# A change to a kernel

A Trainium2 kernel in raw Bass for eight cores. Each change is traced through the code before it is run; then its result is given, and at the end why.

## The inputs

From the reference program:

~~~python
D_MODEL = 4096
BATCH = 1
SEQ = 256
DEPTH = 2
CHUNK = 64
N_META = 16
EPS = 1e-6
NEG_INF = -1e30
A_HEADS = 32
A_KV_HEADS = 4
HEAD_DIM = 64
A_WIDTH = A_HEADS * HEAD_DIM
KV_WIDTH = A_KV_HEADS * HEAD_DIM
WINDOW = 128
WINDOW_CHUNKS = WINDOW // CHUNK
POOL_WINDOWS = (2, 4, 8, 16)
B_GROUPS = len(POOL_WINDOWS)
B_WIDTH = D_MODEL - A_WIDTH
B_GROUP_WIDTH = B_WIDTH // B_GROUPS
C_WIDTH = D_MODEL
CONV_WIDTH = 31
REL_BUCKETS = 32
REL_MAX_DIST = 128
N_EVEN = (DEPTH + 1) // 2
N_ODD = DEPTH // 2
AB_IN = A_WIDTH + 2 * KV_WIDTH + A_WIDTH + B_WIDTH + B_WIDTH
AB_SPLITS = (A_WIDTH, A_WIDTH + KV_WIDTH, A_WIDTH + 2 * KV_WIDTH,
             2 * A_WIDTH + 2 * KV_WIDTH, 2 * A_WIDTH + 2 * KV_WIDTH + B_WIDTH)
C_IN = 3 * C_WIDTH
kernel_name = "hybrid_swa_pool_conformer_trunk"
_drawn_inputs = setup_inputs
def setup_inputs(seed: int = 0) -> dict:
    key = jax.random.key(seed)
    ks = jax.random.split(key, 20)
    f32 = jnp.float32
    nrm = lambda k, shape, s: jax.random.normal(k, shape, f32) * s
    return {
        "x": nrm(ks[0], (BATCH, SEQ, D_MODEL), 1.0),
        "meta_tokens": nrm(ks[1], (N_META, D_MODEL), 1.0),
        "norm_g": 1.0 + nrm(ks[2], (DEPTH, D_MODEL), 0.02),
        "final_norm_g": 1.0 + nrm(ks[3], (D_MODEL,), 0.02),
        "rel_bias": nrm(ks[4], (REL_BUCKETS, A_HEADS), 0.5),
        "w_in_ab": nrm(ks[5], (N_EVEN, D_MODEL, AB_IN), D_MODEL ** -0.5),
        "attn_sinks": nrm(ks[6], (N_EVEN, A_HEADS), 0.5),
        "w_pool": nrm(ks[7], (N_EVEN, B_GROUPS, B_GROUP_WIDTH, B_GROUP_WIDTH), B_GROUP_WIDTH ** -0.5),
        "pool_scale": 1.0 + nrm(ks[8], (N_EVEN, B_WIDTH), 0.05),
        "w_out_ab": nrm(ks[9], (N_EVEN, A_WIDTH + B_WIDTH, D_MODEL), (A_WIDTH + B_WIDTH) ** -0.5),
        "w_in_c": nrm(ks[10], (N_ODD, D_MODEL, C_IN), D_MODEL ** -0.5),
        "dw_w": nrm(ks[11], (N_ODD, CONV_WIDTH, C_WIDTH), CONV_WIDTH ** -0.5),
        "dw_b": nrm(ks[12], (N_ODD, C_WIDTH), 0.02),
        "ln_g": 1.0 + nrm(ks[13], (N_ODD, C_WIDTH), 0.02),
        "ln_b": nrm(ks[14], (N_ODD, C_WIDTH), 0.02),
        "w_out_c": nrm(ks[15], (N_ODD, C_WIDTH, D_MODEL), C_WIDTH ** -0.5),
    }
def setup_inputs(seed=0):
    import zlib
    import numpy as np
    out = dict(_drawn_inputs(seed))
    spreads = {}
    factors = {'norm_g': 3.877,
     'final_norm_g': 8.048,
     'attn_sinks': 64.0,
     'pool_scale': 3.112,
     'dw_b': 4.754,
     'ln_g': 38.569,
     'ln_b': 37.122}
    for name, (base, spread) in spreads.items():
        noise = np.random.default_rng([zlib.crc32(name.encode()), seed]).standard_normal(out[name].shape)
        drawn = base * np.exp(spread * noise) if base else spread * noise
        out[name] = __import__('jax').numpy.asarray(drawn.astype(out[name].dtype))
    for name, factor in factors.items():
        out[name] = (out[name] * factor).astype(out[name].dtype)
    return out
~~~

## The kernel

This version passes the check below. Parts that the changes do not touch are left out, as marked.

~~~python
from contextlib import ExitStack
import math
import numpy as np
import concourse.bass as bass
from concourse import mybir
F32 = mybir.dt.float32
ALU = mybir.AluOpType
ACT = mybir.ActivationFunctionType
AX = mybir.AxisListType
P = 128
D = 4096
KB = D // P
META, SEQ, CHUNK = 16, 256, 64
HEADS, KV, HD = 32, 4, 64
SCALE = HD ** -0.5
TAPS = 31
POOL_W = (2, 4, 8, 16)
EPS = 1e-6
NEG = -1e30
CORES = 8
WORKERS = CORES // 2
NEW = SEQ // WORKERS
HOLD = 53
TG = 32
GROUPS = 3
OWN = GROUPS * TG
LEAD = 16
BAND = 3 * CHUNK
KEYS = BAND + META
OWN_AT = BAND - OWN
HN0 = OWN_AT - LEAD
HN = LEAD + OWN
SUMS = KEYS + GROUPS + 2
ROUNDS = 2 * GROUPS
HEADS_R = 4
PAIRS = 5
MORE = 5
ROW = 2
CH = 2048
STRIP = 512
STRIPS = CH // STRIP
UNITS = {"q": (1, 32), "kv": (1, 8), "ga": (1, 32), "gb": (1, 32), "u": (1, 32), "pool": (1, 4), "out0": (2, 32),
         "vg": (4, 32), "gc": (2, 32), "out1": (2, 32)}
STAGES = (("q", 0), ("ga", 0), ("gb", 0), ("u", 0), ("out0", 0), ("out0", 1), ("gc", 0),
          ("vg", 0), ("vg", 1), ("vg", 2), ("vg", 3), ("gc", 1), ("out1", 0), ("out1", 1))
NCH = {name: n for name, (_, n) in UNITS.items()}
CHUNKS = sum(k * n for k, n in UNITS.values())
POOL_AFTER = ("out0", 0, 7)
X_PARTS = ((0, 1), (1, 3)) + tuple((4 * g, 4) for g in range(1, 8))
X_BEFORE = {0: (0,), 1: (1,), 2: (2,), **{5 * g - 3 - (5 * g - 3) % 2: (g + 1,) for g in range(2, 8)}}
KV_AFTER = {("q", 0, 4 * j + 3): j for j in range(UNITS["kv"][1])}
COLS = {}
NCOL = 0
for _n, _k in (("g0", KB), ("mask", GROUPS * KEYS), ("inv", len(POOL_W) * OWN), ("sink", 2 * HEADS_R), ("g1", KB),
               ("lng", KB), ("lnb", KB), ("dwb", KB), ("pscale", KB // 2), ("dww", KB * TAPS)):
    COLS[_n] = NCOL
    NCOL += _k
EARLY = COLS["mask"]
MATS = ("ident", "same")
def streamed():
    order = []
    for name, k in STAGES:
        for j in range(NCH[name]):
            order.append((name, k, j))
            if (name, k, j) in KV_AFTER:
                order.append(("kv", 0, KV_AFTER[name, k, j]))
            if (name, k, j) == POOL_AFTER:
                order.extend(("pool", 0, i) for i in range(NCH["pool"]))
    return order
PLACE = {chunk: c for c, chunk in enumerate(streamed())}
def place(name, k, j):
    return PLACE[name, k, j]
def end(name, k):
    return place(name, k, NCH[name] - 1) + 1
POOL_FROM = place("gb", 0, 20)
ATTENDED = place("gb", 0, 22)
def loads():
    room = [[(0, CHUNKS)] for _ in range(PAIRS)] + [
        [(end("kv", 0), CHUNKS)],
        [(end("ga", 0), CHUNKS)],
        [(ATTENDED, CHUNKS)],
        [(end("kv", 0), end("pool", 0))],
        [(end("kv", 0), POOL_FROM), (end("pool", 0), end("gc", 0))]]
    free = [0] * len(room)
    out, slot, after = [], {}, {}
    c = 0
    while c < CHUNKS:
        open_ = {p: min(max(free[p], a) for a, b in spans if c + ROW <= b)
                 for p, spans in enumerate(room) if any(c + ROW <= b for _, b in spans)}
        pair = min(open_, key=lambda p: (open_[p], p))
        pairs = (pair,)
        n = ROW * len(pairs)
        after[c] = max(open_[p] for p in pairs)
        slot.update({c + i: ROW * pairs[0] + i for i in range(n)})
        out.extend([(c, 1), (c + 1, 1)] if c in (0, CHUNKS - 2) else [(c, n)])
        c += n
        for p in pairs:
            free[p] = c
    return out, slot, after
TRANSFERS, SLOT, USED_BEFORE = loads()
LANDED = {}
_count = [0] * ROW * (PAIRS + MORE)
for _c, _n in TRANSFERS:
    _count[SLOT[_c]] += 16
    LANDED.update({_c + _i: (SLOT[_c], _count[SLOT[_c]]) for _i in range(_n)})
def build(nc, works_in, wstream, xt, cols_in, bias_in, rows_in, mats_in, gf_in, out):
    with ExitStack() as ctx:
        def sb(name, shape):
            return ctx.enter_context(nc.sbuf_tensor(name, shape, F32))
        def sem(name):
            return ctx.enter_context(nc.semaphore(name))
        raw = sb("raw", [P, ROW * PAIRS, CH])
        cols = sb("cols", [P, NCOL])
        mats = sb("mats", [P, len(MATS), P])
        ones = sb("ones", [P, P])
# ... lines 116 to 129 left out
        def carver(store, size):
            at = 0
            def carve(n, start=None):
                nonlocal at
                at = (at if start is None else start) + n
                assert at <= size
                return store[:, at - n:at]
            return carve
        work = carver(sb("work", [P, 4 * KB * OWN]), 4 * KB * OWN)
        xT = work(KB * KEYS, 0).rearrange("p (k t) -> p k t", k=KB)
        sq = work(2 * 4 * KEYS).rearrange("p (s k t) -> p s k t", s=2, k=4)
        sq_sum = work(len(X_PARTS) * KEYS).rearrange("p (g t) -> p g t", g=len(X_PARTS))
        sq_all = work(2 * P)
        hp = work(2 * 4 * 4 * OWN, 4 * 2 * STRIP).rearrange("p (i f k t) -> p i f k t", i=2, f=4, k=4)
# ... lines 144 to 149 left out
        ycT = work(KB * NEW).rearrange("p (k t) -> p k t", k=KB)
        more_w = work(ROW * CH, 4 * 2 * STRIP + 2 * CH)
        more_h = work(ROW * CH, 0)
        more_p = work(ROW * CH)
        attn = carver(sb("attn", [P, 13952]), 13952)
        half = HEADS_R * KEYS
# ... lines 156 to 172 left out
        def bias_of(r, n):
            rows, first = (bias_first, 0) if r < 4 else (bias_last, 4)
            return rows[:, HEADS_R * (r - first):HEADS_R * (r - first + n), :]
        yT = attn(KB * OWN, 0).rearrange("p (k t) -> p k t", k=KB)
        yb = attn(GROUPS * STRIP).rearrange("p (g c) -> p g c", g=GROUPS)
        more_a = attn(2 * ROW * CH)
        junk = attn(STRIP)
        part = attn(4 * NEW).rearrange("p (i t) -> p i t", i=4)
# ... lines 181 to 186 left out
        sqc = [half.rearrange("p (k t) -> p k t", k=KB // 2)
               for half in (prod_store[:, 0:KB // 2 * NEW], attn(KB // 2 * NEW, 0))]
        rooms = [(0, raw[:, :, :].rearrange("p n w -> p (n w)")), (ROW * PAIRS, more_w), (ROW * (PAIRS + 1), more_a),
                 (ROW * (PAIRS + 3), more_h), (ROW * (PAIRS + 4), more_p)]
        def block_of(c, at, n):
            first, room = [r for r in rooms if r[0] <= SLOT[c]][-1]
            i = CH * (SLOT[c] - first) + at
            return room[:, i:i + n]
        ps = ctx.enter_context(nc.psum_tensor("ps", [P, 8, STRIP], F32))
        def col(name, i=0, n=1):
            return cols[:, COLS[name] + i:COLS[name] + i + n]
        def mat(name):
            return mats[:, MATS.index(name), :]
        def blocks(name, k0, n, t):
            return col(name, k0, n).unsqueeze(2).broadcast_to([P, n, t])
        raw_full = [sem(f"raw_full{s}") for s in range(ROW * (PAIRS + MORE))]
        chunks_used = sem("chunks_used")
        x_loaded = [sem(f"x_loaded{g}") for g in range(len(X_PARTS))]
        gain_in = sem("gain_loaded")
        cols_in_s = sem("columns_loaded")
        mats_in_s = sem("matrices_loaded")
# ... lines 208 to 220 left out
        hn_ready = sem("own_normalised")
        pooled = sem("pooled")
        q_copied = sem("q_copied")
        q_turned = sem("q_turned")
        qT_ready = sem("qT_ready")
        kT_ready = sem("kT_ready")
        vT_copied = sem("values_copied")
        v_turned = sem("values_turned")
        v_ready = sem("v_ready")
        s_done = sem("scores_done")
        s_out = sem("scores_out")
        nm_ready = sem("neg_max_ready")
        sd_ready = sem("sink_diff_ready")
        exp_done = sem("exp_done")
        p_turned = sem("probs_turned")
        pt_ready = sem("probs_t_ready")
        pv_done = sem("pv_done")
        ya_out = sem("attention_out")
        gate_a = sem("gate_a_ready")
        gate_b = sem("gate_b_ready")
        ya_ready = sem("ya_ready")
        yaT_ready = sem("yaT_ready")
        d_copied = sem("pooled_u_copied")
        d_turned = sem("pooled_u_turned")
        dT_ready = sem("pooled_u_t_ready")
        yb_ready = sem("yb_ready")
        ybT_ready = sem("ybT_ready")
        h_ready = sem("h_ready")
        h_squared = sem("h_squared")
        h1T_ready = sem("h1T_ready")
        rms1_mm = sem("rms1_summed")
        rms1_out = sem("rms1_added")
        rstd1_ready = sem("rstd1_ready")
        sig_done = sem("glu_sigmoid_ready")
        u_ready = sem("glu_ready")
        uT_ready = sem("glu_t_ready")
        conv_done = sem("conv_done")
        ln_mean_mm = sem("ln_mean_summed")
        parts_added = sem("ln_parts_added")
        centred = sem("ln_centred")
        squares_added = sem("ln_squares_added")
        ln_squared = sem("ln_squared")
        ln_var_mm = sem("ln_var_summed")
        ln_scaled = sem("ln_scaled")
        ln_silu = sem("ln_silu_ready")
        gate_c = sem("gate_c_ready")
        cT_ready = sem("gate_c_t_ready")
        yc_ready = sem("yc_ready")
        h2_squared = sem("h2_squared")
        h2_gained = sem("final_gain_applied")
        rms2_mm = sem("rms2_summed")
        rstd2_ready = sem("rstd2_ready")
        out_ready = [sem(f"out_ready{n}") for n in range(2)]
        out_done = sem("out_stored")
        dve_step = sem("dve_step")
        held = sem("held")
        block = ctx.enter_context(nc.Block())
        @block.sync
        def _(sp):
            with sp.If(sp.value_load(works_in, min_val=0, max_val=1) == 1):
                for c, n in TRANSFERS:
                    for part_ in X_BEFORE.get(c, ()):
                        k0, kn = X_PARTS[part_]
                        sp.dma_start(xT[:, k0:k0 + kn, :], xt[:, k0:k0 + kn, :]).then_inc(x_loaded[part_], 16)
                    if USED_BEFORE.get(c):
                        if SLOT[c] // ROW in (PAIRS, PAIRS + 3, PAIRS + 4):
                            sp.wait_ge(hn_ready, 4)
                        if SLOT[c] // ROW == PAIRS + 1:
                            sp.wait_ge(s_out, 4)
                        if SLOT[c] // ROW == PAIRS + 2:
                            sp.wait_ge(yaT_ready, GROUPS)
                        sp.wait_ge(chunks_used, USED_BEFORE[c])
                    sp.dma_start(block_of(c, 0, n * CH), wstream[:, c:c + n, :].rearrange("p n w -> p (n w)"))\
                        .then_inc(raw_full[SLOT[c]], 16)
                for g in range(2):
                    sp.wait_ge(out_ready[0], g + 1)
                    sp.dma_start(out[:, 0, g, :], o[:, 0, g, :]).then_inc(out_done, 16)
                sp.wait_ge(out_done, 64)
        @block.gpsimd
        def _(pool):
            with pool.If(pool.value_load(works_in, min_val=0, max_val=1) == 1):
                nc.gpsimd.memset(ones[:, :], 1.0).then_inc(ones_set, 1)
                nc.gpsimd.memset(sq_all[:, KEYS:], 1.0).then_inc(ones_set, 1)
                pool.wait_ge(bias_in_s, 32)
                pool.wait_ge(cols_in_s, 16)
                for g in range(GROUPS):
                    rows = bias_of(2 * g, 2)
                    nc.gpsimd.tensor_tensor(rows, rows,
                                            col("mask", KEYS * g, KEYS).unsqueeze(1).broadcast_to([P, 8, KEYS]),
                                            ALU.add).then_inc(bias_ready, 1)
        @block.tensor
        def _(pe):
            with pe.If(pe.value_load(works_in, min_val=0, max_val=1) == 1):
                def landed(c):
                    slot, count = LANDED[c]
                    pe.wait_ge(raw_full[slot], count)
                def unit(name, k, bank, stationary, groups, free=(), late=(), hooks=(), ready=(), onto=None):
                    hooks, ready = dict(hooks), dict(ready)
                    for j in range(NCH[name]):
                        for task in hooks.get(j, ()):
                            task()
                        if j == 0:
                            for s, n in free:
                                pe.wait_ge(s, n)
                            if onto is not None:
                                for i, g in enumerate(groups):
                                    nc.tensor.matmul(ps[:, bank + i, :], mat("ident"), onto(g), start=True, stop=False)
                        if j in ready:
                            pe.wait_ge(*ready[j])
                        c = place(name, k, j)
                        landed(c)
                        for i, g in enumerate(groups):
                            if j == 0 and i in late:
                                pe.wait_ge(*late[i])
                            for s in range(STRIPS):
                                mm = nc.tensor.matmul(ps[TG * s:TG * s + TG, bank + i, :], stationary(j, s, g),
                                                      block_of(c, STRIP * s, STRIP),
                                                      start=j == 0 and onto is None, stop=j == NCH[name] - 1)
                        mm.then_inc(chunks_used, 1)
                def own_x(kb, s, g):
                    return xT[:, kb, OWN_AT + TG * g:OWN_AT + TG * g + TG]
                def own(kb, s, g):
                    return hown[:, kb, LEAD + TG * g:LEAD + TG * g + TG]
                def input_sums():
                    pe.wait_ge(ones_set, 2)
                    pe.wait_ge(sq_total, 1)
                    nc.tensor.matmul(ps[:, 3, 0:KEYS], ones[:, :], sq_all[:, 0:KEYS], start=True, stop=True)
                    for g in range(GROUPS):
                        for s in range(STRIPS):
                            at = OWN_AT + TG * g
                            nc.tensor.matmul(ps[TG * s:TG * s + TG, 3, KEYS + g:KEYS + g + 1], sq_all[:, at:at + TG],
                                             ones[:, 0:1], start=True, stop=True)
                    for i in range(2):
# ... lines 354 to 357 left out
                def keys_values(j):
                    def task():
                        c = place("kv", 0, j)
                        landed(c)
                        for kb in range(4 * j, 4 * j + 4):
                            for b, bank in enumerate((6, 7, 4, 5)):
                                mm = nc.tensor.matmul(ps[:, bank, 0:KEYS], block_of(c, STRIP * (kb % 4) + P * b, P),
                                                      xT[:, kb, :], start=kb == 0, stop=kb == KB - 1)
                        mm.then_inc(chunks_used, 1)
                    return task
                def values_turn():
                    pe.wait_ge(vT_copied, 2)
                    pe.wait_ge(qT_ready, 2)
                    for b in range(2):
                        nc.tensor.transpose(ps[:, 7, P * b:P * b + P], vT[:, b, 0:P], mat("ident"))
                        tr = nc.tensor.transpose(ps[0:KEYS - P, 7, KV * HD + P * b:KV * HD + P * b + P],
                                                 vT[:, b, P:KEYS], mat("ident"))
                    tr.then_inc(v_turned, 1)
                def turn(bank, src, done, *waits):
                    def task():
                        for s, n in waits:
                            pe.wait_ge(s, n)
                        for b in range(4):
                            tr = nc.tensor.transpose(ps[:, bank, P * b:P * b + P], src[:, P * b:P * b + P],
                                                     mat("ident"))
                        tr.then_inc(done, 1)
                    return task
# ... lines 385 to 400 left out
                def probs_turn(r):
                    def task():
                        pe.wait_ge(exp_done, r + 1)
                        for e in range(HEADS_R):
                            nc.tensor.transpose(ps[:, 6, P * e:P * e + P], lg[:, e, 0:P], mat("ident"))
                            tr = nc.tensor.transpose(ps[0:KEYS - P, 7, P * e:P * e + P], lg[:, e, P:KEYS],
                                                     mat("ident"))
                        tr.then_inc(p_turned, 1)
                    return task
                def weighted_values(r):
                    def task():
                        pe.wait_ge(pt_ready, r + 1)
                        for e in range(HEADS_R):
                            par, b = e // 2, e % 2
                            for s in range(STRIPS):
                                out_ = ps[TG * s:TG * s + TG, 6, HD * (2 * b + par):HD * (2 * b + par) + HD]
                                lhs = slice(P * e + TG * s, P * e + TG * s + TG)
                                kv = slice(HD * s, HD * s + HD)
                                nc.tensor.matmul(out_, pt[:, 0, lhs], v[:, 0, kv], start=True, stop=False)
                                mm = nc.tensor.matmul(out_, pt[0:KEYS - P, 1, lhs], v[0:KEYS - P, 1, kv],
                                                      start=False, stop=True)
                        mm.then_inc(pv_done, 1)
                    return task
                def pool_products():
                    pe.wait_ge(dT_ready, GROUPS)
                    for j in range(NCH["pool"]):
                        c = place("pool", 0, j)
                        landed(c)
                        for g in range(GROUPS):
                            for s in range(STRIPS):
                                mm = nc.tensor.matmul(ps[TG * s:TG * s + TG, 3 + g, :], dT[:, g, j, TG * s:TG * s + TG],
                                                      block_of(c, STRIP * s, STRIP),
                                                      start=j == 0, stop=j == NCH["pool"] - 1)
                        mm.then_inc(chunks_used, 1)
                def hidden_sums():
                    pe.wait_ge(h_squared, 2 * GROUPS)
                    for n in range(2):
                        mm = nc.tensor.matmul(ps[:, 6, 0:GROUPS], mat("same"), ssq[:, n, :], start=n == 0, stop=n == 1)
                    mm.then_inc(rms1_mm, 1)
                def token_sums(parts, bank, done, *waits):
                    def task():
                        for s, n in waits:
                            pe.wait_ge(s, n)
                        for i, src in enumerate(parts):
                            mm = nc.tensor.matmul(ps[:, bank, 0:NEW], ones[:, :], src, start=i == 0,
                                                  stop=i == len(parts) - 1)
                        mm.then_inc(done, 1)
                    return task
                every = tuple(range(GROUPS))
                unit("q", 0, 0, own_x, every, ready={k0: (xg_ready, g + 1) for g, (k0, _) in enumerate(X_PARTS)},
                     hooks={**{4 * g + 4: [keys_values(g)] for g in range(7)}, 30: [input_sums]})
                keys_values(7)()
                pe.wait_ge(mats_in_s, 16)
                unit("ga", 0, 3, own, every, free=((var_ready, 1),), late={1: (vT_copied, 1), 2: (vT_copied, 2)},
                     ready={8 * i: (hn_ready, i + 1) for i in range(4)}, hooks={
                    2: [turn(6, q[:, 0, :], q_turned, (q_copied, 1), (kT_ready, 1))],
                    3: [turn(7, q[:, 1, :], q_turned, (q_copied, 2))],
                    5: [values_turn],
                    6: [turn(6, q[:, 2, :], q_turned, (q_copied, 3), (qT_ready, 1))],
                    9: [scores(0)], 12: [probs_turn(0)], 14: [weighted_values(0)],
                    16: [scores(1)], 19: [probs_turn(1)], 21: [weighted_values(1)],
                    23: [scores(2)], 26: [probs_turn(2)], 28: [weighted_values(2)], 30: [scores(3)]})
                unit("gb", 0, 0, own, every, free=((q_copied, 3),), hooks={
                    2: [probs_turn(3)], 4: [weighted_values(3)],
                    6: [scores(4)], 9: [probs_turn(4)], 11: [weighted_values(4)],
                    13: [scores(5)], 16: [probs_turn(5)], 18: [weighted_values(5)]})
                unit("u", 0, 3, lambda kb, s, g: hp[:, kb // 4 % 2, s, kb % 4, TG * g:TG * g + TG], every,
                     free=((gate_a, 3),), ready={4 * i: (pooled, i + 1) for i in range(8)})
                unit("out0", 0, 0, lambda kb, s, g: yT[:, kb, TG * g:TG * g + TG], every, free=((gate_b, 3),),
                     ready={0: (yaT_ready, 3), 16: (ybT_ready, 3)}, hooks={
                    2: [turn(6, d[:, 0, :], d_turned, (d_copied, 1))],
                    3: [turn(7, d[:, 1, :], d_turned, (d_copied, 2))],
                    5: [turn(6, d[:, 2, :], d_turned, (d_copied, 3), (dT_ready, 1))],
                    8: [pool_products]})
                unit("out0", 1, 3, lambda kb, s, g: yT[:, kb, TG * g:TG * g + TG], every, free=((yb_ready, 3),))
                def h1(kb, s, g):
                    return h1T[:, kb, TG * g:TG * g + TG]
                unit("gc", 0, 0, h1, every[1:], free=((h_ready, 3),), ready={0: (h1T_ready, 3), 16: (h1T_ready, 6)},
                     hooks={16: [hidden_sums]})
                unit("vg", 0, 3, h1, every, free=((h_ready, 6),))
                unit("vg", 1, 0, h1, every, free=((gate_c, 2),))
                unit("vg", 2, 3, h1, every, free=((u_ready, 3),))
                unit("vg", 3, 0, h1, every, free=((u_ready, 6),))
                unit("gc", 1, 3, h1, every[1:], free=((u_ready, 9),), hooks={
                    22: [token_sums([part[:, i, :] for i in range(4)], 7, ln_mean_mm, (parts_added, 4))],
                    25: [token_sums([part[:, i, :] for i in range(2)], 6, ln_var_mm, (squares_added, 2),
                                    (rms1_out, 1))]})
                def yc(kb, s, g):
                    return ycT[:, kb, TG * (g - 1):TG * g]
                unit("out1", 0, 0, yc, every[1:], free=((u_ready, 12),), onto=lambda g: h[:, g, 0, :],
                     ready={0: (yc_ready, 1), 16: (yc_ready, 2)})
                def first_sums():
                    pe.wait_ge(h2_squared, 2)
                    pe.wait_ge(centred, 1)
                    nc.tensor.matmul(ps[:, 7, 0:2], mat("same"), ss2[:, 0, :], start=True, stop=False)
                unit("out1", 1, 3, yc, every[1:], free=((gate_c, 4),), onto=lambda g: h[:, g, 1, :],
                     hooks={6: [first_sums]})
                pe.wait_ge(h2_squared, 4)
                nc.tensor.matmul(ps[:, 7, 0:2], mat("same"), ss2[:, 1, :], start=False, stop=True).then_inc(rms2_mm, 1)
        @block.vector
        def _(dve):
            works = dve.value_load(works_in, min_val=0, max_val=1)
            with dve.If(works == 0):
                idle = raw[0:1, :, :]
                nc.vector.memset(idle, 0.0).then_inc(held, 1)
                for i in range(HOLD):
                    dve.wait_ge(held, i + 1)
                    nc.vector.tensor_tensor(idle, idle, idle, ALU.mult).then_inc(held, 1)
                dve.wait_ge(held, HOLD + 1)
            with dve.If(works == 1):
                steps = 0
                def after(ins):
                    nonlocal steps
                    steps += 1
                    ins.then_inc(dve_step, 1)
                    return steps
                def variance(src, r):
                    nc.vector.tensor_scalar(r[:, 0, :], src, 1.0 / D, EPS, ALU.mult, ALU.add).then_inc(var_ready, 1)
                def inverse_root(k, r):
                    var, t, root = r[:, 0, :], r[:, 1, :], r[:, 2, :]
                    dve.wait_ge(root_ready, k)
                    n = after(nc.vector.reciprocal(root, root))
                    dve.wait_ge(dve_step, n)
                    n = after(nc.vector.tensor_tensor(t, root, root, ALU.mult))
                    dve.wait_ge(dve_step, n)
                    n = after(nc.vector.scalar_tensor_tensor(t, t, -0.5, var, ALU.mult, ALU.mult))
                    dve.wait_ge(dve_step, n)
                    return nc.vector.scalar_tensor_tensor(root, t, 1.5, root, ALU.add, ALU.mult)
                def pool_tokens(i):
                    k0 = 4 * i
                    if i == 0:
                        dve.wait_ge(chunks_used, POOL_FROM)
                    if i >= 2:
                        dve.wait_ge(pooled, i)
                        dve.wait_ge(chunks_used, place("u", 0, k0 - 5) + 1)
                    src = hown[:, k0:k0 + 4, :]
                    a, w = src, 1
                    for f in range(4):
                        while w < POOL_W[f]:
                            b = pb if a is pa else pa
                            n = after(nc.vector.tensor_tensor(b[:, :, 2 * w - 1:], a[:, :, 2 * w - 1:],
                                                              a[:, :, w - 1:HN - w], ALU.add))
                            dve.wait_ge(dve_step, n)
                            a, w = b, 2 * w
                        inv = col("inv", OWN * f, OWN).unsqueeze(1).broadcast_to([P, 4, OWN])
                        dst = hp[:, i % 2, f, :, :]
                        n = after(nc.vector.tensor_tensor(dst, a[:, :, LEAD:], inv, ALU.mult))
                        dve.wait_ge(dve_step, n)
                        ins = nc.vector.tensor_tensor(dst, dst, src[:, :, LEAD:], ALU.subtract)
                    ins.then_inc(pooled, 1)
                def softmax_max(r):
                    def two(x):
                        return x.rearrange("p (a b) -> p a b", a=2)
                    sink = col("sink", HEADS_R * (r % 2), HEADS_R)
                    dve.wait_ge(s_done, r + 1)
                    nc.vector.scalar_tensor_tensor(
                        lg.rearrange("p (a b) k -> p a (b k)", a=2), ps[:, 6:8, 0:2 * KEYS], SCALE,
                        bias_of(r, 1).rearrange("p (a b) k -> p a (b k)", a=2),
                        ALU.mult, ALU.add).then_inc(s_out, 1)
                    dve.wait_ge(s_out, r + 1)
                    i = after(nc.vector.tensor_reduce(mx, lg, AX.X, ALU.max))
                    dve.wait_ge(dve_step, i)
                    i = after(nc.vector.tensor_tensor(mx, mx, sink, ALU.max))
                    dve.wait_ge(dve_step, i)
                    nc.vector.tensor_scalar(nm, mx, -1.0, None, ALU.mult).then_inc(nm_ready, 1)
                    dve.wait_ge(nm_ready, r + 1)
                    nc.vector.tensor_tensor(sd, nm, sink, ALU.add).then_inc(sd_ready, 1)
                def softmax_sum(r):
                    dve.wait_ge(exp_done, r + 1)
                    i = after(nc.vector.tensor_tensor(tot, sm, es, ALU.add))
                    dve.wait_ge(dve_step, i)
                    return after(nc.vector.reciprocal(rec, tot))
                def attention_out(r, i):
                    dve.wait_ge(pv_done, r + 1)
                    dve.wait_ge(dve_step, i)
                    at = 256 * (r % 2)
                    nc.vector.tensor_tensor(
                        ya[:, r // 2, at:at + 256].rearrange("p (b a c) -> p b a c", b=2, a=2),
                        ps[:, 6, 0:256].rearrange("p (b a c) -> p b a c", b=2, a=2),
                        rec.rearrange("p (a b) -> p b a", a=2).unsqueeze(3).broadcast_to([P, 2, 2, HD]),
                        ALU.mult).then_inc(ya_out, 1)
                def group(x, k0, g, n=16):
                    return x[:, k0:k0 + n, TG * g:TG * g + TG]
                def turned(dst, src):
                    return nc.vector.transpose(dst, src.rearrange("p (b c) -> p b c", c=TG))
                dve.wait_ge(gain_in, 16)
                for g, (k0, n) in enumerate(X_PARTS):
                    dve.wait_ge(sq_ready, g + 1)
                    k = slice(k0, k0 + n)
                    nc.vector.tensor_tensor(xT[:, k, :], xT[:, k, :], blocks("g0", k0, n, KEYS), ALU.mult)\
                        .then_inc(xg_ready, 1)
                    nc.vector.tensor_reduce(sq_sum[:, g, :], sq[:, g % 2, 0:n, :].rearrange("p k t -> p t k"), AX.X,
                                            ALU.add).then_inc(sq_added, 1)
                dve.wait_ge(sq_added, len(X_PARTS))
                nc.vector.tensor_reduce(sq_all[:, 0:KEYS], sq_sum.rearrange("p g t -> p t g"), AX.X, ALU.add)\
                    .then_inc(sq_total, 1)
# ... lines 597 to 600 left out
                nc.vector.tensor_copy(rcol[:, :], root0[:, 2, KEYS:SUMS]).then_inc(rstd0_ready, 1)
                dve.wait_ge(xg_ready, len(X_PARTS))
                for i in range(4):
                    nc.vector.tensor_tensor(hown[:, 8 * i:8 * i + 8, :], xT[:, 8 * i:8 * i + 8, HN0:HN0 + HN],
                                            root0[:, 2, HN0:HN0 + HN].unsqueeze(1).broadcast_to([P, 8, HN]),
                                            ALU.mult).then_inc(hn_ready, 1)
# ... lines 607 to 641 left out
                def hidden(n):
                    dve.wait_ge(chunks_used, end("out0", n))
                    for g in range(GROUPS):
                        nc.vector.tensor_tensor(h[:, g, n, :], ps[:, 3 * n + g, :], h[:, g, n, :], ALU.add)\
                            .then_inc(h_ready, 1)
                def hidden_t(n):
                    i = 0
                    for g in range(GROUPS):
                        dve.wait_ge(h_ready, GROUPS * n + g + 1)
                        i = after(turned(group(h1T, 16 * n, g), h[:, g, n, :]))
                    for g in range(GROUPS):
                        dve.wait_ge(dve_step, i - GROUPS + 1 + g)
                        nc.vector.tensor_tensor(group(h1T, 16 * n, g), group(h1T, 16 * n, g),
                                                blocks("g1", 16 * n, 16, TG), ALU.mult).then_inc(h1T_ready, 1)
# ... lines 656 to 665 left out
                def glu(i):
                    bank = 3 - 3 * (i % 2)
                    for g in range(GROUPS):
                        dve.wait_ge(sig_done, GROUPS * i + g + 1)
                        nc.vector.scalar_tensor_tensor(sg[:, g, :], ps[:, bank + g, 0:STRIP // 2], root1[:, 2, g:g + 1],
                                                       sg[:, g, :], ALU.mult, ALU.mult).then_inc(u_ready, 1)
                    if i:
                        dve.wait_ge(conv_done, i)
                    for g in range(GROUPS):
                        dve.wait_ge(u_ready, GROUPS * i + g + 1)
                        turned(group(uT, 0, g, 8), sg[:, g, :]).then_inc(uT_ready, 1)
                def by_token(x):
                    return x.rearrange("p k t -> p t k")
                def convolve(i):
                    dve.wait_ge(uT_ready, GROUPS * (i + 1))
                    for f in range(8):
                        k0 = 8 * i + f
                        first = uT[:, f, OWN - NEW - TAPS + 1:OWN]
                        windows = bass.AP(first.tensor, first.offset, [first.ap[0], (1, NEW), (1, TAPS)])
                        taps = col("dww", TAPS * k0, TAPS).unsqueeze(1)
                        step = after(nc.vector.tensor_tensor(prod, windows, taps.broadcast_to([P, NEW, TAPS]),
                                                             ALU.mult))
                        dve.wait_ge(dve_step, step)
                        step = after(nc.vector.tensor_reduce(y[:, k0, :], prod, AX.X, ALU.add))
                        dve.wait_ge(dve_step, step)
                    yn = y[:, 8 * i:8 * i + 8, :]
                    nc.vector.tensor_tensor(yn, yn, blocks("dwb", 8 * i, 8, NEW), ALU.add).then_inc(conv_done, 1)
                    dve.wait_ge(conv_done, i + 1)
                    nc.vector.tensor_reduce(part[:, i, :], by_token(yn), AX.X, ALU.add).then_inc(parts_added, 1)
                def gate_t(n):
                    for g in range(2):
                        dve.wait_ge(gate_c, 2 * n + g + 1)
                        turned(group(ycT, 16 * n, g), sgc[:, g, :]).then_inc(cT_ready, 1)
                gate_t(0)
                for i in range(4):
                    glu(i)
                    convolve(i)
                def tokens(row):
                    return row.unsqueeze(1).broadcast_to([P, KB, NEW])
                dve.wait_ge(ln_mean_mm, 1)
                i = after(nc.vector.tensor_scalar(mu[:, :], ps[:, 7, 0:NEW], 1.0 / D, None, ALU.mult))
                dve.wait_ge(dve_step, i)
                nc.vector.tensor_tensor(y, y, tokens(mu[:, :]), ALU.subtract).then_inc(centred, 1)
                for n in range(2):
                    dve.wait_ge(ln_squared, n + 1)
                    nc.vector.tensor_reduce(part[:, n, :], by_token(sqc[n]), AX.X, ALU.add)\
                        .then_inc(squares_added, 1)
                dve.wait_ge(ln_var_mm, 1)
                variance(ps[:, 6, 0:NEW], root2)
                i = after(inverse_root(3, root2))
                dve.wait_ge(dve_step, i)
                i = after(nc.vector.tensor_tensor(y, y, tokens(root2[:, 2, :]), ALU.mult))
                dve.wait_ge(dve_step, i)
                i = after(nc.vector.tensor_tensor(y, y, blocks("lng", 0, KB, NEW), ALU.mult))
                dve.wait_ge(dve_step, i)
                nc.vector.tensor_tensor(y, y, blocks("lnb", 0, KB, NEW), ALU.add).then_inc(ln_scaled, 1)
                dve.wait_ge(ln_silu, 1)
                for n in range(2):
                    if n:
                        gate_t(1)
                    dve.wait_ge(cT_ready, 2 * n + 2)
                    k = slice(16 * n, 16 * n + 16)
                    nc.vector.tensor_tensor(ycT[:, k, :], ycT[:, k, :], y[:, k, :], ALU.mult).then_inc(yc_ready, 1)
                dve.wait_ge(gf_in_s, 16)
                for n in range(2):
                    for g in range(2):
                        dve.wait_ge(h2_squared, 2 * n + g + 1)
                        nc.vector.tensor_tensor(o[:, n, g, :], ps[:, 3 * n + g, :], gf[:, n, :], ALU.mult)\
                            .then_inc(h2_gained, 1)
                dve.wait_ge(rms2_mm, 1)
                variance(ps[:, 7, 0:2], root3)
                inverse_root(4, root3).then_inc(rstd2_ready, 1)
                dve.wait_ge(rstd2_ready, 1)
                for g in range(2):
                    nc.vector.tensor_scalar(o[:, 0, g, :], o[:, 0, g, :], root3[:, 2, g:g + 1], None, ALU.mult)\
                        .then_inc(out_ready[0], 1)
        @block.scalar
        def _(act):
            with act.If(act.value_load(works_in, min_val=0, max_val=1) == 1):
                def copy(dst, src, done):
                    nc.scalar.activation(dst, src, ACT.Copy).then_inc(done, 1)
                def root(k, r):
                    act.wait_ge(var_ready, k)
                    nc.scalar.activation(r[:, 2, :], r[:, 0, :], ACT.Sqrt).then_inc(root_ready, 1)
                act.dma_start(cols[:, 0:EARLY], cols_in[:, 0:EARLY]).then_inc(gain_in, 16)
                for g, (k0, n) in enumerate(X_PARTS):
                    act.wait_ge(x_loaded[g], 16)
                    if g >= 2:
                        act.wait_ge(sq_added, g - 1)
                    nc.scalar.activation(sq[:, g % 2, 0:n, :], xT[:, k0:k0 + n, :], ACT.Square).then_inc(sq_ready, 1)
                    if g == 6:
                        act.dma_start(mats[:, :, :], mats_in).then_inc(mats_in_s, 16)
                        act.dma_start(cols[:, EARLY:], cols_in[:, EARLY:]).then_inc(cols_in_s, 16)
                        act.dma_start(bias_first, bias_in[:, 0:4 * HEADS_R, :]).then_inc(bias_in_s, 16)
                        act.dma_start(bias_last, bias_in[:, 4 * HEADS_R:, :]).then_inc(bias_in_s, 16)
                root(1, root0)
                act.wait_ge(chunks_used, end("kv", 0))
                for b in range(2):
                    copy(vT[:, b, :], ps[:, 4 + b, 0:KEYS], vT_copied)
                act.wait_ge(rstd0_ready, 1)
                for g in range(GROUPS):
                    nc.scalar.activation(q[:, g, :], ps[:, g, :], ACT.Copy, scale=rcol[:, g:g + 1]).then_inc(q_copied, 1)
                def queries_t(g, bank):
                    act.wait_ge(q_turned, g + 1)
                    copy(qT[g].rearrange("p b c -> p (b c)"), ps[:, bank, :], qT_ready)
                queries_t(0, 6)
                queries_t(1, 7)
                act.wait_ge(v_turned, 1)
                nc.scalar.activation(v[0:KEYS - P, 1, :], ps[0:KEYS - P, 7, KV * HD:], ACT.Copy,
                                     scale=rcol[0:KEYS - P, 4:5])
                nc.scalar.activation(v[:, 0, :], ps[:, 7, 0:KV * HD], ACT.Copy, scale=rcol[:, 3:4]).then_inc(v_ready, 1)
                queries_t(2, 6)
                def exps(r):
                    act.wait_ge(nm_ready, r + 1)
                    for e in range(HEADS_R):
                        nc.scalar.activation(lg[:, e, :], lg[:, e, :], ACT.Exp, bias=nm[:, e:e + 1],
                                             accum_out=sm[:, e:e + 1])
                    act.wait_ge(sd_ready, r + 1)
                    nc.scalar.activation(es, sd, ACT.Exp).then_inc(exp_done, 1)
                def probs_t(r):
                    act.wait_ge(p_turned, r + 1)
                    nc.scalar.activation(pt[0:KEYS - P, 1, :], ps[0:KEYS - P, 7, :], ACT.Copy)
                    copy(pt[:, 0, :], ps[:, 6, :], pt_ready)
                for r in range(3):
                    exps(r)
                    probs_t(r)
                act.wait_ge(chunks_used, end("ga", 0))
                for g in range(GROUPS):
                    nc.scalar.activation(sga[:, g, :], ps[:, 3 + g, :], ACT.Silu).then_inc(gate_a, 1)
                for r in range(3, ROUNDS):
                    exps(r)
                    probs_t(r)
                act.wait_ge(chunks_used, end("gb", 0))
                for g in range(GROUPS):
                    nc.scalar.activation(yb[:, g, :], ps[:, g, :], ACT.Silu).then_inc(gate_b, 1)
                act.wait_ge(chunks_used, end("u", 0))
                for g in range(GROUPS):
                    copy(d[:, g, :], ps[:, 3 + g, :], d_copied)
                for g, bank in enumerate((6, 7, 6)):
                    act.wait_ge(d_turned, g + 1)
                    copy(dT[:, g, :, :].rearrange("p b c -> p (b c)"), ps[:, bank, :], dT_ready)
                act.wait_ge(chunks_used, end("pool", 0))
                act.dma_start(h.rearrange("p g n c -> p (g n c)"), rows_in).then_inc(h_in, 16)
                act.dma_start(gf.rearrange("p n c -> p (n c)"), gf_in).then_inc(gf_in_s, 16)
# ... lines 810 to 818 left out
                def rstd1(g):
                    return root1[:, 2, g:g + 1]
                def gate(i):
                    act.wait_ge(chunks_used, end("vg", i))
                    if i:
                        act.wait_ge(uT_ready, GROUPS * i)
                    bank = 3 - 3 * (i % 2)
                    for g in range(GROUPS):
                        nc.scalar.activation(sg[:, g, :], ps[:, bank + g, STRIP // 2:], ACT.Sigmoid, scale=rstd1(g))\
                            .then_inc(sig_done, 1)
                def gate_silu(n):
                    act.wait_ge(chunks_used, end("gc", n))
                    if n:
                        act.wait_ge(cT_ready, 2 * n)
                    for g in range(2):
                        nc.scalar.activation(sgc[:, g, :], ps[:, 3 * n + g, :], ACT.Silu, scale=rstd1(g + 1))\
                            .then_inc(gate_c, 1)
# ... lines 836 to 865 left out
def buckets(rel):
    n = np.abs(rel)
    nf = np.maximum(n, 1).astype(np.float32)
    large = 8 + (np.log(nf / np.float32(8)) / np.float32(math.log(16.0)) * np.float32(8)).astype(np.int32)
    return np.where(rel > 0, 16, 0) + np.where(n < 8, n, np.minimum(large, 15))
def worker_tables(w):
    p0 = META + NEW * w - (OWN - NEW)
    keys = np.concatenate([np.arange(p0 + OWN - BAND, p0 + OWN), np.arange(META)])
    queries = np.arange(p0, p0 + OWN)
    chunk_q, chunk_k = (queries - META) // CHUNK, (keys - META) // CHUNK
    band = (keys[None] >= META) & (queries[:, None] >= META) & (chunk_k[None] <= chunk_q[:, None]) \
        & (chunk_k[None] >= chunk_q[:, None] - 1)
    seen = np.where(np.arange(KEYS)[None] >= BAND, True, band)
    mask = np.where(seen, 0.0, NEG).astype(np.float32)
    inv = np.array([1.0 / np.clip(queries + 1, 1, w_) for w_ in POOL_W], np.float32)
    return keys, queries, mask, buckets(keys[None] - queries[:, None]), inv
def kernel(**inputs):
# ... lines 883 to 886 left out
    def units(w):
        return w.reshape(KB, P, -1, CH).transpose(2, 0, 1, 3).reshape(-1, P, CH)
    turn = np.arange(D).reshape(2, STRIPS, KB // 2, TG).swapaxes(1, 2).reshape(D)
    glu = w_c[:, 0:2 * D].reshape(D, 2, 2, STRIPS, 2, STRIP // 2).transpose(0, 2, 4, 3, 1, 5).reshape(D, 2 * D)
    kv = w_ab[:, 2048:2560].reshape(8, 4, P, STRIP).transpose(0, 2, 1, 3).reshape(8, P, CH)
    pool = a["w_pool"][0].reshape(4, 4, P, STRIP).transpose(1, 2, 0, 3).reshape(4, P, CH)
    parts = {"q": units(w_ab[:, 0:2048]), "kv": kv, "ga": units(w_ab[:, 2560:4608]), "u": units(w_ab[:, 4608:6656]),
             "gb": units(w_ab[:, 6656:8704]), "pool": pool, "out0": units(a["w_out_ab"][0][turn]), "vg": units(glu[turn]),
             "gc": units(w_c[turn, 2 * D:]), "out1": units(a["w_out_c"][0][turn])}
    wstream = np.stack([parts[name][NCH[name] * k + j] for name, k, j in streamed()], 1)
    def chan(v):
        return v.reshape(-1, P).T
    def strips(v):
        return np.tile(v.reshape(GROUPS, TG, *v.shape[1:]).swapaxes(0, 1), (STRIPS,) + (1,) * v.ndim)
# ... lines 901 to 909 left out
    for core in range(CORES):
        keys, queries, mask, bucket, inv = worker_tables(core // 2)
        xt = tokens[far + keys].T.reshape(KB, P, KEYS).transpose(1, 0, 2)
        rows = tokens[far + queries].reshape(GROUPS, TG, 2, STRIPS, STRIP).transpose(3, 1, 0, 2, 4).reshape(P, -1)
        bias = a["rel_bias"][bucket][:, :, heads].reshape(GROUPS, TG, KEYS, 4, 8).transpose(3, 1, 0, 4, 2)
        cols = np.concatenate([chan(a["norm_g"][0]), strips(mask).reshape(P, -1),
                               np.broadcast_to(inv.reshape(1, -1), (P, inv.size)), sink, chan(a["norm_g"][1][turn]),
                               chan(a["ln_g"][0][turn]), chan(a["ln_b"][0][turn]), chan(a["dw_b"][0][turn]), chan(a["pool_scale"][0][turn[:D // 2]]),
                               dww], 1)
        one = {"w_stream": wstream, "x_t": xt, "cols_in": cols, "bias_in": bias.reshape(P, 2 * GROUPS * HEADS_R, KEYS),
               "rows_in": rows, "mats_in": mats, "gf_in": gf}
        in_maps.append({k: np.ascontiguousarray(v) for k, v in one.items()})
    nc = bacc.Bacc("TRN2", target_bir_lowering=False, num_devices=1)
    aps = {k: nc.dram_tensor(k, v.shape, F32, kind="ExternalInput").ap() for k, v in in_maps[0].items()}
    for core in range(CORES):
        in_maps[core]["works"] = np.array([[core % 2 == 0]], np.int32)
    out = nc.dram_tensor("out_t", (P, 2, 2, STRIP), F32, kind="ExternalOutput").ap()
    works = nc.dram_tensor("works", (1, 1), mybir.dt.int32, kind="ExternalInput").ap()
    build(nc, works, aps["w_stream"], aps["x_t"], aps["cols_in"], aps["bias_in"], aps["rows_in"], aps["mats_in"],
          aps["gf_in"], out)
    r = run_bass_kernel_spmd(nc, in_maps, core_ids=list(range(CORES)))
# ... lines 931 to 934 left out
~~~

## The check

Each version is built for the chip and then run in the instruction-level simulator with its race detector on. The run must end, and the outputs must be finite and agree with the reference within bounds. A version can fail by a data race, a semaphore race, a deadlock, NaN or inf, wrong values, a read of memory that it has not written, or a refusal by the build. The simulator fills memory that was never written with NaN and refuses most reads of bytes that still belong to an earlier tile.

## Change 1, to the kernel above

~~~diff
--- before.py
+++ after.py
@@ -47,7 +47,7 @@
 CHUNKS = sum(k * n for k, n in UNITS.values())
 POOL_AFTER = ("out0", 0, 7)
 X_PARTS = ((0, 1), (1, 3)) + tuple((4 * g, 4) for g in range(1, 8))
-X_BEFORE = {0: (0,), 1: (1,), 2: (2,), **{5 * g - 3 - (5 * g - 3) % 2: (g + 1,) for g in range(2, 8)}}
+X_BEFORE = {1: (1,), 2: (2,), **{5 * g - 3 - (5 * g - 3) % 2: (g + 1,) for g in range(2, 8)}}
 KV_AFTER = {("q", 0, 4 * j + 3): j for j in range(UNITS["kv"][1])}
 COLS = {}
 NCOL = 0
@@ -277,11 +277,18 @@
         block = ctx.enter_context(nc.Block())
         @block.sync
         def _(sp):
+            def x_load(i):
+                k0, n = X_PARTS[i]
+                sp.dma_start(xT[:, k0:k0 + n, :], xt[:, k0:k0 + n, :]).then_inc(x_loaded[i], 16)
+            def load(c, n):
+                sp.dma_start(block_of(c, 0, n * CH), wstream[:, c:c + n, :].rearrange("p n w -> p (n w)"))\
+                    .then_inc(raw_full[SLOT[c]], 16)
+            x_load(0)
+            load(*TRANSFERS[0])
             with sp.If(sp.value_load(works_in, min_val=0, max_val=1) == 1):
-                for c, n in TRANSFERS:
-                    for part_ in X_BEFORE.get(c, ()):
-                        k0, kn = X_PARTS[part_]
-                        sp.dma_start(xT[:, k0:k0 + kn, :], xt[:, k0:k0 + kn, :]).then_inc(x_loaded[part_], 16)
+                for c, n in TRANSFERS[1:]:
+                    for i in X_BEFORE.get(c, ()):
+                        x_load(i)
                     if USED_BEFORE.get(c):
                         if SLOT[c] // ROW in (PAIRS, PAIRS + 3, PAIRS + 4):
                             sp.wait_ge(hn_ready, 4)
@@ -290,8 +297,7 @@
                         if SLOT[c] // ROW == PAIRS + 2:
                             sp.wait_ge(yaT_ready, GROUPS)
                         sp.wait_ge(chunks_used, USED_BEFORE[c])
-                    sp.dma_start(block_of(c, 0, n * CH), wstream[:, c:c + n, :].rearrange("p n w -> p (n w)"))\
-                        .then_inc(raw_full[SLOT[c]], 16)
+                    load(c, n)
                 for g in range(2):
                     sp.wait_ge(out_ready[0], g + 1)
                     sp.dma_start(out[:, 0, g, :], o[:, 0, g, :]).then_inc(out_done, 16)
@@ -741,13 +747,13 @@
                         .then_inc(out_ready[0], 1)
         @block.scalar
         def _(act):
+            act.dma_start(cols[:, 0:EARLY], cols_in[:, 0:EARLY]).then_inc(gain_in, 16)
             with act.If(act.value_load(works_in, min_val=0, max_val=1) == 1):
                 def copy(dst, src, done):
                     nc.scalar.activation(dst, src, ACT.Copy).then_inc(done, 1)
                 def root(k, r):
                     act.wait_ge(var_ready, k)
                     nc.scalar.activation(r[:, 2, :], r[:, 0, :], ACT.Sqrt).then_inc(root_ready, 1)
-                act.dma_start(cols[:, 0:EARLY], cols_in[:, 0:EARLY]).then_inc(gain_in, 16)
                 for g, (k0, n) in enumerate(X_PARTS):
                     act.wait_ge(x_loaded[g], 16)
                     if g >= 2:
~~~

### Trace

1. The hunks in order.
 - `X_BEFORE` loses its key 0. It decides when parts of `xT` are loaded on the SP queue.
 - The sync block gains the helpers `x_load` and `load`, plus two calls outside `sp.If(...)`: `x_load(0)` and `load(*TRANSFERS[0])`. They touch `xT[:, 0:1, :]`, `x_loaded[0]`, one raw slot and `raw_full[SLOT[0]]`.
 - The loop runs over `TRANSFERS[1:]`, with `x_load(i)` in place of the inline DMA.
 - The loop body ends with `load(c, n)` in place of the inline weight DMA.
 - The scalar block issues `cols[:, 0:EARLY]` with `gain_in` ahead of `act.If`, and the copy inside goes.

2. First trips on a worker core. `loads()` at c=0: every `free` entry is 0 and the first `PAIRS` rooms begin at 0, so `min(open_, key=...)` gives pair 0. `slot.update` gives SLOT[0]=0 and SLOT[1]=1. The line `out.extend([(c, 1), (c + 1, 1)] if c in (0, CHUNKS - 2) ...)` makes TRANSFERS[0]=(0,1) and TRANSFERS[1]=(1,1). Previously c=0 issued part 0 and then chunk 0. Now `x_load(0)` and `load(0, 1)` give the same pair in the same order. Was a wait dropped for c=0? `after[0]` is 0, so `if USED_BEFORE.get(c)` was false and no wait existed.

3. Remaining trips. `X_PARTS` is (0,1),(1,3),(4,4),...,(28,4). For g=2 the key is 7-1=6, for g=3 12, for g=4 17-1=16, for g=5 22, for g=6 27-1=26, for g=7 32. Keys 1 and 2 carry parts 1 and 2, and key 6 carries part 3. After the two single transfers, starts are 2, 4, 6, ..., so each key is met. Part 7 is loaded at c=26 and part 8 at c=32. Parts 1 to 8 are each loaded once inside the loop and part 0 once outside it, so every `x_loaded[g]` reaches 16, as `act.wait_ge(x_loaded[g], 16)` needs.

4. Counts for weights. `_count[SLOT[_c]] += 16` is formed over all of `TRANSFERS`, so chunk 0 expects `raw_full[0]` at 16. The hoisted `load` increments it by 16 once. The next use of slot 0 lies in the loop and waits on `chunks_used` at `USED_BEFORE[c]`. That agrees with `landed(c)`.

5. Scope of helper names. In `x_load(i)` the locals `k0, n` belong to the function, so the loop's `n` is not altered. In `load(c, n)` the destination is `block_of(c, 0, n * CH)`. For c=0 the room lookup gives first=0, i=0, and the operand is flattened `raw[:, 0:2048]`, that is `raw[:, 0, :]` on all 128 partitions, in SBUF. The source is one DRAM chunk of the same width. Both are plain copies on SP, which suits a hardware descriptor queue.

6. The gain load. On a worker, `cols[:, 0:EARLY]` is written by the ACT DMA and read on the vector engine after `dve.wait_ge(gain_in, 16)`. The increment still happens once. The second DMA covers `cols[:, EARLY:]`, which is disjoint. On a worker the move only issues the load before the value load.

7. What do the hoisted instructions do on a core where `works` is 0? `kernel` sets `in_maps[core]["works"] = np.array([[core % 2 == 0]], np.int32)`, so cores 1, 3, 5 and 7 have 0. All eight are run by `core_ids=list(range(CORES))`. Before the change each SP, ACT, PE and Pool body was inside `If(... == 1)`, so an odd core issued no tensor DMA. Now its SP issues the part 0 load into `xT` and the chunk 0 load into `raw[:, 0, :]`, and its ACT issues the gain load.

8. Who else touches those bytes on an odd core? `xT` lives in `work`, and `cols` is its own tensor. The only printed body that runs when `works` is 0 is the vector engine's first `If`. It has `idle = raw[0:1, :, :]`, then `nc.vector.memset(idle, 0.0).then_inc(held, 1)`, then 53 trips of `nc.vector.tensor_tensor(idle, idle, idle, ALU.mult).then_inc(held, 1)`. These touch `raw` only, so `xT` and `cols` have no rival there.

9. Does `idle` meet chunk 0? `idle` is partition 0, all ROW*PAIRS = 10 slots of 2048 fp32, that is elements 0 to 20479. The chunk 0 DMA writes partitions 0 to 127, elements 0 to 2047. The overlap is partition 0, elements 0 to 2047, 8192 bytes. The DMA writes them, the memset writes them, and every multiply reads and writes them.

10. Is there an order between the two? The vector branch waits only on `held`: trip 0 waits for 1, a middle trip i=26 for 27, the last i=52 for 53, then 54 at the end. Only the memset and the multiplies increment `held`. The DMA increments `raw_full[0]`, and its waiter is `landed` in the PE body, which the odd core skips. The hoisted SP lines wait on nothing. `works = dve.value_load(...)` reads an input and signals nothing to SP. No edge runs in either direction. The Trainium skill's overview page says the engines run in parallel and synchronise only through semaphores, and calls unsynchronised concurrent access a real hazard.

11. Could timing keep them apart? The memset covers 20480 elements at one cycle each, about 21 µs at 0.96 GHz, and 53 longer-or-equal multiplies follow. The DMA is issued at the start and moves 1 MiB, which the Trainium skill's DMA page puts at about 6 µs. It therefore overlaps the memset or lands just around it. Even a lucky interval is no order, since no wait orders this DMA against the vector engine.

12. Do values suffer? The idle result is never stored in the printed lines, and weights of small size squared repeatedly shrink, so no NaN or wrong output follows on an odd core. The worker cores skip the `works == 0` branch, so their slot 0 is written only by their own loads.

13. Deadlock on odd cores: the `held` chain reaches 54 by itself, and the extra increments have no waiter. No instruction waits for ever.

14. Weighing. Worker cores stay sound: counts, order and coverage are the same. On odd cores the chunk 0 DMA writes `raw[0:1, 0, :]` while the vector engine sets and squares the same bytes, with no semaphore between them. This is present on every schedule of such a core and is met within the first microseconds. The forecast is that the race detector reports SP's DMA against the vector memset or a multiply on `raw`, before any output comparison.

Verdict before the run: it fails with a data race (chance of passing: 8 in 100).

### Result

The version failed with a data race.

~~~text
RaceCondition: Single-core race (core 0)
WRITE(raw) without proper synchronization with prior op WRITE(raw) that updates raw_full0 to 16, but this WRITE only waited on raw_full0 >= 0. The prior op is SDMA packets on HWDGE queue of SP (qSPDynamicHW) engines 0,1,2,3,4,5,6,7,8,9,10,11,12,13,14,15 (#1 on engine 0).
Prior Instruction I-53 :  SP DMACopy out=[dt.float32@raw_set:[[20480, 128], [1, 2048]]] in=[dt.float32@w_stream_set:[[942080, 128], [1, 2048]]] queue=qSPDynamicHW mode=Copy oob_is_err=True cce_op=AluOpType.bypass single_packet=False ant_dge_precooked=True  update:S[raw_full0]+=16
Current Instruction I-6650 : DVE Memset out=[dt.float32@raw_set:[[20480, 1], [1, 20480]]] mode=Const constant=0  update:S[held]++1
~~~

## Trying a fix

Steps 9 and 10 found this: DMA I-53, hoisted `load(*TRANSFERS[0])`, writes `raw`; memset I-6650 waits only for `raw_full0 >= 0`. The idle branch must wait for 16 before touching `idle`. The other two hoisted loads also lack a waiter there; the same place supplies both.

~~~diff
--- before.py
+++ after.py
@@ -509,4 +509,7 @@
             with dve.If(works == 0):
                 idle = raw[0:1, :, :]
+                dve.wait_ge(raw_full[0], 16)
+                dve.wait_ge(x_loaded[0], 16)
+                dve.wait_ge(gain_in, 16)
                 nc.vector.memset(idle, 0.0).then_inc(held, 1)
                 for i in range(HOLD):
~~~

The memset now follows the full count of the chunk 0 load, and the `held` chain puts every multiply behind the memset. Each of the three waits asks for 16, which its one unconditional DMA supplies on every core, so none can hang. Worker cores skip the branch and are unchanged. The remaining risk is a left-out line that uses these buffers on an idle core, or a second fault hidden by the first; both look small. Chance of passing: 91 in 100.

The patched version passed the check.

The run confirms that waiting for `raw_full[0]` at 16 before the memset cures the fault for the check; the patched version was not run on a chip. The waits on `x_loaded[0]` and `gain_in` order more than this overlap needs, and no run tested them alone. All three hoisted loads stay, but the idle work no longer overlaps them. By the code, starting `idle` at slot 1 would also separate the bytes; that was not run.

## Why change 1 failed

The Trainium skill's overview and DMA pages give the rule: engines and DMAs are ordered only by semaphores, and a DMA by its full count. Before the change the load sat inside the `If`, so idle cores never issued it. By the code, idle bytes feed no output and workers skip this branch, so a chip's results would not change; not run.

On a chip. Only the checker objects to this; by the code and the pages no harm to the result on a chip follows (not run).

The trace in hindsight. The forecast was right. Steps 9 and 10 decided it and hold: the shared bytes and the missing edge are what the message reports, with the memset as the second access.

The message labels the race "core 0", while the printed assignment gives core 0 a `works` of 1; the printed lines do not explain that label. The result bears out step 11 in that timing does not excuse the pair. Steps 6 and 8, on `cols` and `xT`, are consistent with the patched version, which keeps those hoisted loads, though it also waits for both before the idle work.

To carry over. When a DMA is moved out of a conditional to start earlier, list what the other branch does to the destination bytes, and find the wait that orders the two or keep the bytes apart; the check asks for this even if that branch's data is never used.
